# A change to a kernel

A Trainium2 kernel in raw Bass. Each change is traced through the code before it is run; then its result is given, and at the end why.

## The inputs

From the reference program:

~~~python
D_MODEL = 1024
BATCH = 1
SEQ = 512
DEPTH = 2
GRID_W = 64
CTX_LEN = 256
EPS = 1e-6
POOL_WINDOWS = (2, 4, 8, 16)
POOL_GROUPS = len(POOL_WINDOWS)
POOL_GROUP_DIM = D_MODEL // 8
POOL_WIDTH = POOL_GROUPS * POOL_GROUP_DIM
SGU_HEADS = 4
SGU_HEAD_DIM = D_MODEL // 8
SGU_WIDTH = SGU_HEADS * SGU_HEAD_DIM
CHUNK = 128
AB_IN = 2 * POOL_WIDTH + 3 * SGU_WIDTH
AB_MIX = POOL_WIDTH + SGU_WIDTH
FNET_HEADS = 4
FNET_HEAD_DIM = D_MODEL // 8
FNET_WIDTH = FNET_HEADS * FNET_HEAD_DIM
MLA_HEADS = 8
QK_NOPE = 64
QK_ROPE = 32
V_DIM = 64
Q_LORA = D_MODEL // 4
KV_LORA = D_MODEL // 8
MLA_WIDTH = MLA_HEADS * V_DIM
CD_IN = 2 * FNET_WIDTH + Q_LORA + KV_LORA + QK_ROPE + MLA_WIDTH
CD_MIX = FNET_WIDTH + MLA_WIDTH
ROPE_AXIS = QK_ROPE // 2
ROPE_BASE = 10000.0
Q_BLOCK = 128
ALPHA = (2 * DEPTH) ** 0.25
BETA = (8 * DEPTH) ** -0.25
N_EVEN = (DEPTH + 1) // 2
N_ODD = DEPTH // 2
CHUNK_2 = 64
HEAD_DIM = 64
N_HEADS_TOTAL = D_MODEL // HEAD_DIM
N_HEADS_B = N_HEADS_TOTAL // 4
def setup_inputs(seed=0):
    out = dict(first_inputs(seed))
    for name, value in second_inputs(seed + 1).items():
        if name != "x":
            out[name + "_2"] = value
    return out
def setup_inputs(seed=0):
    import zlib
    import numpy as np
    out = dict(_drawn_inputs(seed))
    spreads = {}
    factors = {'ctx': 8.0,
     'c_ctx': 5.279,
     'ab_b_mod': 8.0,
     'ab_pool_scale': 8.0,
     'ab_sgu_b': 8.0,
     'cd_b_mod': 8.0,
     'cd_q_norm': 8.0,
     'cd_kv_norm': 8.0,
     'cd_w_q_up': 6.632,
     'diff_lambda_k1_2': 8.0,
     'rel_bias_2': 2.681}
    for name, (base, spread) in spreads.items():
        noise = np.random.default_rng([zlib.crc32(name.encode()), seed]).standard_normal(out[name].shape)
        drawn = base * np.exp(spread * noise) if base else spread * noise
        out[name] = __import__('jax').numpy.asarray(drawn.astype(out[name].dtype))
    for name, factor in factors.items():
        out[name] = (out[name] * factor).astype(out[name].dtype)
    return out
~~~

## The kernel

This version passes the check below. Parts that the changes do not touch are left out, as marked.

~~~python
from contextlib import ExitStack
import math
import numpy as np
import concourse.bass as bass
from concourse import mybir
F32 = mybir.dt.float32
F32R = mybir.dt.float32r
ACT = mybir.ActivationFunctionType
ALU = mybir.AluOpType
AX = mybir.AxisListType
P = 128
D = 1024
KT = D // P
L = 512
LC = 256
LA = L + LC
NT = L // P
NC = LC // P
BANK = 512
EPS = 1e-6
DEPTH = 2
ALPHA = (2 * DEPTH) ** 0.25
POOL_WINDOWS = (2, 4, 8, 16)
HALO = 8
FF = 2816
FT = FF // P
NOPE, ROPE, HEADS = 64, 32, 8
QK = NOPE + ROPE
NEG = -1e30
CW = 256
VECS = [("ab_b_mod", 24), ("cd_b_mod", 24), ("c", 8), ("c_ctx", 8), ("ab_pool_scale", 4),
        ("cd_q_norm", 2), ("cd_kv_norm", 1), ("ffn1_pre_g_2", 16), ("mix_pre_g_2", 16),
        ("ffn2_pre_g_2", 16)]
VOFF = {}
for _n, _k in VECS:
    VOFF[_n] = sum(k for m, k in VECS[:[n for n, _ in VECS].index(_n)])
NVEC = sum(k for _, k in VECS)
class Engine:
    def __init__(self, sem):
        self.sem, self.count, self.queue, self.seen = sem, 0, [], {}
    def wait(self, marks):
        for sem, value in marks:
            if value > self.seen.get(id(sem), 0):
                self.seen[id(sem)] = value
                self.queue.append(lambda eng, s=sem, v=value: eng.wait_ge(s, v))
    def op(self, build, after=(), mark=True):
        self.wait(after)
        if not mark:
            self.queue.append(build)
            return None
        self.count += 1
        self.queue.append(lambda eng, b=build, s=self.sem: b(eng).then_inc(s, 1))
        return (self.sem, self.count)
    def now(self):
        return [(self.sem, self.count)] if self.count else []
class Slot:
    def __init__(self, *tiles):
        self.tiles, self.free = tiles, []
class Ring:
    def __init__(self, slots):
        self.slots, self.at = slots, 0
    def take(self):
        self.at += 1
        return self.slots[(self.at - 1) % len(self.slots)]
def build(nc, A, out):
    ctx = ExitStack()
    names = [0]
    def sem(name):
        return ctx.enter_context(nc.semaphore(name))
    def sb(scope, name, shape, dt=F32):
        names[0] += 1
        return scope.enter_context(nc.sbuf_tensor(f"{name}_{names[0]}", shape, dt))
    with ctx:
        pe, act, dve, pool = (Engine(sem(n)) for n in ("pe_done", "act_done", "dve_done", "pool_done"))
        sp = Engine(None)
        dma_sems = []
        def load(dst, src, after=(), s=None):
            if s is None:
                s = [sem(f"landed_{len(dma_sems)}"), 0]
                dma_sems.append(s)
            s[1] += 16
            sp.wait(after)
            sp.queue.append(lambda eng, s0=s[0]: eng.dma_start(dst, src).then_inc(s0, 16))
            return (s[0], s[1])
        psum = ctx.enter_context(nc.psum_tensor("psum", [P, 8 * BANK], F32))
        bank_free = {b: [] for b in range(8)}
        def bank(b, n=BANK, off=0):
            return psum[:, b * BANK + off:b * BANK + off + n]
        raw_ring = Ring([Slot(sb(ctx, "raw", [P, 2048]), [sem(f"raw_landed_{i}"), 0]) for i in range(2)])
        split_ring = Ring([Slot(sb(ctx, "w_hi", [P, 2048], F32R), sb(ctx, "w_lo", [P, 2048], F32R))
                           for _ in range(2)])
        X = sb(ctx, "X", [P, NT, D])
        main_hi = sb(ctx, "h_hi", [P, KT, L], F32R)
        main_lo = sb(ctx, "h_lo", [P, KT, L], F32R)
        cols = sb(ctx, "cols", [P, NVEC])
        ident = sb(ctx, "ident", [P, P])
        ones = sb(ctx, "ones", [P, P])
        half = sb(ctx, "minus_half", [P, 8])
        work_ring = Ring([Slot(sb(ctx, "work", [P, BANK])) for _ in range(3)])
        stat_ring = Ring([Slot(sb(ctx, "stat", [P, 32])) for _ in range(8)])
        def fence():
            marks = pe.now() + act.now() + dve.now() + pool.now()
            for e in (pe, act, dve, pool, sp):
                e.wait([m for m in marks if m[0] is not e.sem])
            for e in (act, dve, pool):
                e.wait(e.now())
            return marks
        plan = []
        def kview(t, nk):
            return t[:, :].rearrange("p (k n) -> p k n", k=nk)
        def add_cols(w, c0, n, split=True):
            plan.append((w[:, c0:c0 + n].rearrange("(k p) n -> p k n", p=P), KT, n, split))
        def add_rows(w, r0):
            plan.append((w[r0:r0 + 2 * P, :].rearrange("(k p) n -> p k n", p=P), 2, D, True))
        def add_down(w, rows):
            for r in range(0, rows, 2 * P):
                add_rows(w, r)
        LATE_MOD = [("ab_w_mod", c0) for c0 in range(2 * D, 3 * D, CW)] + [("cd_w_mod", c0) for c0 in range(0, 3 * D, CW)]
        MODS_BEHIND = (2, 2, 2, 2, 2, 2, 1, 1, 1, 1)
        for ch in range(10):
            add_cols(A["ab_w_in"][0], ch * CW, CW)
            for w, c0 in LATE_MOD[sum(MODS_BEHIND[:ch]):sum(MODS_BEHIND[:ch + 1])]:
                add_cols(A[w][0], c0, CW, split=False)
        add_down(A["ab_w_out"][0], D)
        add_down(A["ab_w_out"][0], D)
        for c0, n in ((0, 256), (256, 256), (512, 256), (768, 256), (1024, 256), (1280, 160), (1440, 256), (1696, 256)):
            add_cols(A["cd_w_in"][0], c0, n)
        for c0 in (0, 256):
            plan.append((A["cd_fnet_w"][0][:, c0:c0 + 256].rearrange("(k p) n -> p k n", p=P), 4, 256, True))
        add_down(A["cd_w_out"][0], D)
        MIX_CHUNKS = [(1920, 256), (2176, 256), (2432, 256), (2688, 256), (2944, 128), (0, 256), (256, 256), (512, 256),
                      (768, 256), (1024, 128), (1152, 256), (1408, 256), (1664, 256)]
        for layer in range(DEPTH):
            for f in (1, 2):
                if f == 2:
                    for c0, n in MIX_CHUNKS:
                        add_cols(A["w_in_2"][layer], c0, n)
                    add_down(A["w_out_2"][layer], D)
                for c0 in range(0, FF, CW):
                    add_cols(A[f"ffn{f}_w_gate_2"][layer], c0, CW)
                    add_cols(A[f"ffn{f}_w_up_2"][layer], c0, CW)
                add_down(A[f"ffn{f}_w_down_2"][layer], FF)
        class Chunk:
            pass
        raws = []
        consumed = [False] * len(plan)
        at = {"prepared": 0}
        ready_chunks, in_use = [], []
        def top_up():
            while len(raws) < len(plan) and (len(raws) < 2 or consumed[len(raws) - 2]):
                src, nk, n, _ = plan[len(raws)]
                slot = raw_ring.take()
                dst = slot.tiles[0][:, 0:nk * n].rearrange("p (k n) -> p k n", k=nk)
                raws.append((slot, load(dst, src, slot.free, slot.tiles[1])))
        def prepare_chunk():
            i = at["prepared"]
            if i >= len(plan):
                return
            at["prepared"] += 1
            _, nk, n, split = plan[i]
            raw_slot, landed = raws[i]
            raw = raw_slot.tiles[0]
            c = Chunk()
            c.index, c.nk, c.n, c.split = i, nk, n, split
            w = nk * n
            if split:
                slot = split_ring.take()
                hi, lo = slot.tiles
                made_hi = act.op(lambda e: e.activation(hi[:, 0:w], raw[:, 0:w], ACT.Copy),
                                 [landed] + slot.free)
                made_lo = dve.op(lambda e: e.tensor_tensor(lo[:, 0:w], raw[:, 0:w], hi[:, 0:w].bitcast(F32),
                                                           ALU.subtract), [landed, made_hi] + slot.free)
                raw_slot.free = [made_lo]
                consumed[i] = True
                c.slot, c.ready = slot, [made_lo, made_hi]
                c.hi = hi[:, 0:w].rearrange("p (k n) -> p k n", k=nk)
                c.lo = lo[:, 0:w].rearrange("p (k n) -> p k n", k=nk)
            else:
                c.slot, c.ready = raw_slot, [landed]
                c.raw = raw[:, 0:w].rearrange("p (k n) -> p k n", k=nk)
            top_up()
            ready_chunks.append(c)
        def release(count=None):
            for c in in_use[:count]:
                c.slot.free = pe.now() if c.split else pe.now() + dve.now()
                consumed[c.index] = True
            del in_use[:count]
            top_up()
        def next_chunk(beside=False):
            if not beside:
                release()
            if not ready_chunks:
                prepare_chunk()
            c = ready_chunks.pop(0)
            in_use.append(c)
            if not beside and not ready_chunks:
                prepare_chunk()
            return c
        rot = Ring(list(range(8)))
        def take1():
            return rot.take()
        def take2():
            if rot.at % 2:
                rot.take()
            b = rot.take()
            rot.take()
            return b
        def tokens(h, k, off, n):
            return h[0][:, k, off:off + n] if off < L else h[1][:, k, off - L:off - L + n]
        def mm(o, lhsT, rhs, start, stop, after=(), mark=False):
            return pe.op(lambda e: e.matmul(o, lhsT, rhs, start=start, stop=stop, skip_group_check=True), after, mark)
        def mm3(o, st_hi, st_lo, mv_hi, mv_lo, start, stop, after=(), mark=False):
            mm(o, st_hi, mv_hi, start, False, after)
            mm(o, st_hi, mv_lo, False, False)
            return mm(o, st_lo, mv_hi, False, stop, (), mark)
        def tt(eng, o, a, b, op, after=()):
            return eng.op(lambda e: e.tensor_tensor(o, a, b, op), after)
        def ts(o, a, s1, s2, op0, op1, after=()):
            if op1 is None:
                return dve.op(lambda e: e.tensor_scalar(o, a, s1, None, op0), after)
            return dve.op(lambda e: e.tensor_scalar(o, a, s1, s2, op0, op1), after)
        def stt(o, a, s, b, op0, op1, after=()):
            return dve.op(lambda e: e.scalar_tensor_tensor(out=o, in0=a, scalar=s, in1=b, op0=op0, op1=op1), after)
        def actv(o, a, func, after=(), **kw):
            return act.op(lambda e: e.activation(o, a, func, **kw), after)
        def split_pair(hi, lo, src, after):
            made_hi = actv(hi, src, ACT.Copy, after)
            made_lo = tt(dve, lo, src, hi.bitcast(F32), ALU.subtract, [made_hi] + list(after))
            return [made_hi, made_lo]
        def work(n=BANK):
            slot = work_ring.take()
            return slot, slot.tiles[0][:, 0:n]
        def stat():
            slot = stat_ring.take()
            return slot, slot.tiles[0]
        def rsqrt(o, a, n, scale, after, weight=1.0):
            biased = ts(a, a, scale / weight ** 2, EPS / weight ** 2, ALU.mult, ALU.add, after)
            return tt(pool, o, a, half[:, 0:n], ALU.pow, [biased, made_half])
# ... lines 239 to 252 left out
        bank_free[0] = [cols_in]
        vec_done = fence()
        vec_scope.close()
        def col(name, k, n=1):
            return cols[:, VOFF[name] + k:VOFF[name] + k + n]
        first = ExitStack()
        silu_c = sb(first, "silu_c", [P, KT, 2])
        mod = sb(first, "mod", [P, 24, 2])
        mod_cd = sb(first, "mod_odd", [P, 24, 2])
        scale1 = sb(first, "one_plus_scale", [P, KT, 2])
        gate_rows = sb(first, "gate_rows", [P, 2, D])
        mod_row_ring = Ring([Slot(sb(first, "mod_row", [2, CW])) for _ in range(2)])
        def mod_product(w, wait):
            b = take1()
            for k in range(KT):
                m = mm(psum[0:2, b * BANK:b * BANK + CW], silu_c[:, k, :], w[:, k, :], k == 0, k == KT - 1,
                       wait + silu_ready + bank_free[b], mark=k == KT - 1)
            slot = mod_row_ring.take()
            row = slot.tiles[0]
            d = actv(row[:, :], psum[0:2, b * BANK:b * BANK + CW], ACT.Copy, [m] + slot.free)
            bank_free[b] = [d]
            return slot, row, d, m
        def mod_turn(product, mod, bias_name, ch):
            slot, row, d, _ = product
            b = take1()
            for j in range(2):
                m = pe.op(lambda e, j=j: e.transpose(bank(b, 2, 2 * j), row[:, j * P:(j + 1) * P], ident[0:2, 0:2]),
                          [d] + bank_free[b], mark=True)
            slot.free = [m]
            d = tt(dve, mod[:, 2 * ch:2 * ch + 2, :], bank(b, 4).rearrange("p (j s) -> p j s", s=2),
                   col(bias_name, 2 * ch, 2).unsqueeze(2).broadcast_to([P, 2, 2]), ALU.add, [m])
            bank_free[b] = [d]
            return d
        def gate_row(s, after, mod):
            for h in range(2):
                b = take1()
                for j in range(4):
                    slot, diag = work(P)
                    d = ts(diag, ident[:, :], mod[:, 16 + 4 * h + j, s:s + 1], None, ALU.mult, None, list(after) + slot.free)
                    m = mm(bank(b, P, j * P), ones[:, :], diag, True, True, [d, made_ones] + bank_free[b], mark=True)
                    slot.free = [m]
                g = actv(gate_rows[:, s, h * BANK:(h + 1) * BANK], bank(b), ACT.Copy, [m])
                bank_free[b] = [g]
            return g
        def turn(src, dst_hi, dst_lo, off, scale, shift, after, banks=None):
            marks = []
            for h in range(2):
                b = banks[h] if banks else take1()
                for k in range(4):
                    m = pe.op(lambda e, k=k, h=h, b=b: e.transpose(bank(b, P, k * P), src[:, (4 * h + k) * P:(4 * h + k + 1) * P],
                                                                  ident[:, :]), list(after) + bank_free[b], mark=k == 3)
                slot, w = work()
                wv = w.rearrange("p (k n) -> p k n", k=4)
                pv = bank(b).rearrange("p (k n) -> p k n", k=4)
                if h == 0 and shift is not None:
                    for k in range(4):
                        d = actv(wv[:, k, :], pv[:, k, :], ACT.Identity, [m] + slot.free, scale=scale[:, k:k + 1], bias=shift[:, k:k + 1])
                    bank_free[b] = [d]
                    slot.free = split_pair(tokens(dst_hi, slice(0, 4), off, P), tokens(dst_lo, slice(0, 4), off, P), wv, [d])
                    marks += slot.free
                    continue
                d = tt(dve, wv, pv, scale[:, 4 * h:4 * h + 4].unsqueeze(2).broadcast_to([P, 4, P]), ALU.mult, [m] + slot.free)
                bank_free[b] = [d]
                if shift is not None:
                    d = tt(dve, wv, wv, shift[:, 4 * h:4 * h + 4].unsqueeze(2).broadcast_to([P, 4, P]), ALU.add, [d])
                ks = slice(4 * h, 4 * h + 4)
                slot.free = split_pair(tokens(dst_hi, ks, off, P), tokens(dst_lo, ks, off, P), wv, [d])
                marks += slot.free
            return marks
        def project(c, j, n, hi, lo, ranges, ready, sink, take=take1):
            for r, (off, width) in enumerate(ranges):
                b = take()
                for k in range(KT):
                    m = mm3(psum[0:n, b * BANK:b * BANK + width], c.hi[:, k, j:j + n], c.lo[:, k, j:j + n],
                            tokens(hi, k, off, width), tokens(lo, k, off, width), k == 0, k == KT - 1,
                            c.ready + list(ready) + bank_free[b], mark=k == KT - 1)
                bank_free[b] = sink(r, psum[0:n, b * BANK:b * BANK + width], m)
        def project_tokens(c, hi, lo, tiles, ready, sink, take=take1):
            for t_ in tiles:
                b = take()
                for k in range(KT):
                    m = mm3(bank(b, c.n), tokens(hi, k, t_ * P, P), tokens(lo, k, t_ * P, P),
                            c.hi[:, k, :], c.lo[:, k, :], k == 0, k == KT - 1,
                            c.ready + list(ready) + bank_free[b], mark=k == KT - 1)
                bank_free[b] = sink(t_, bank(b, c.n), m)
        def down(nk, hi, lo, offs, ready, sink, follow=None):
            def part(c, ch, i, mark):
                for h in range(2):
                    b = 2 * i + h
                    for kk in range(2):
                        k = 2 * ch + kk
                        m = mm3(bank(b), tokens(hi, k, offs[i], P), tokens(lo, k, offs[i], P),
                                c.hi[:, kk, h * BANK:(h + 1) * BANK], c.lo[:, kk, h * BANK:(h + 1) * BANK],
                                k == 0, k == nk - 1, c.ready + list(ready[i]) + bank_free[b],
                                mark=mark and h == 1 and kk == 1)
                return m
            chunks, n = nk // 2, len(offs)
            for ch in range(chunks - 2):
                c = next_chunk()
                for i in range(n):
                    part(c, ch, i, ch < 1 or i == n - 1)
            pair = [next_chunk(), next_chunk(beside=True)]
            part(pair[0], chunks - 2, 0, False)
            for i in range(n):
                if i == 0:
                    part(pair[0], chunks - 2, 1, n == 2)
                elif i > 1:
                    part(pair[0], chunks - 2, i, i == n - 1)
                if i == n - 1:
                    release(1)
                if i > 1 and follow:
                    follow(i - 2)
                if i == n - 1:
                    prepare_chunk()
                m = part(pair[1], chunks - 1, i, True)
                bank_free[2 * i] = bank_free[2 * i + 1] = sink(i, psum[:, 2 * i * BANK:(2 * i + 2) * BANK], m)
            release()
            prepare_chunk()
            rot.at = 0
        def residual_layer_norm(dst, y, grow, g_row, b_row, after):
            done = []
            for h in range(2):
                slot, w = work()
                sl = slice(h * BANK, (h + 1) * BANK)
                m = tt(dve, w, y[:, sl], grow[:, sl], ALU.mult, list(after) + slot.free)
                done.append(m)
                m = stt(dst[:, sl], dst[:, sl], ALPHA, w, ALU.mult, ALU.add, [m])
                slot.free = [m]
            slot, s_ = stat()
            for h in range(2):
                st_m = dve.op(lambda e, h=h: e.bn_stats(s_[:, 6 * h:6 * h + 6], dst[:, h * BANK:(h + 1) * BANK]), [m] + slot.free)
            agg = dve.op(lambda e: e.bn_aggr(s_[:, 12:14], s_[:, 0:12]), [st_m])
            r = rsqrt(s_[:, 14:15], s_[:, 13:14], 1, 1.0, [agg])
            nb = stt(s_[:, 15:16], s_[:, 12:13], -1.0, s_[:, 14:15], ALU.mult, ALU.mult, [r, agg])
            n = actv(dst, dst, ACT.Identity, [r, nb], scale=s_[:, 14:15], bias=s_[:, 15:16])
            slot.free = [n]
            g = tt(dve, dst, dst, g_row, ALU.mult, [n] + rows_ready)
            return done, tt(pool, dst, dst, b_row, ALU.add, [g] + rows_ready)
        ctx_scope, ab = ExitStack(), ExitStack()
        h_hi = (main_hi, sb(first, "ctx_hi", [P, KT, LC], F32R))
        h_lo = (main_lo, sb(first, "ctx_lo", [P, KT, LC], F32R))
        CTX = sb(ctx_scope, "CTX", [P, NC, D])
        mod_scope = ExitStack()
        mod_ring = Ring([Slot(sb(mod_scope, "mod_w", [P, KT, CW]), [sem(f"mod_w_landed_{i}"), 0]) for i in range(6)])
        mod_plan = [("ab_w_mod", c0) for c0 in range(0, 2 * D, CW)]
        mod_loads = []
        def load_mod():
            if mod_plan:
                w, c0 = mod_plan.pop(0)
                slot = mod_ring.take()
                src = A[w][0][:, c0:c0 + CW].rearrange("(k p) n -> p k n", p=P)
                mod_loads.append((slot, load(slot.tiles[0][:, :, :], src, slot.free + vec_done, slot.tiles[1])))
        for _ in range(6):
            load_mod()
        x_in = load(X[:, :, :], A["x"][0].rearrange("(t p) d -> p t d", p=P))
        ctx_in = load(CTX[:, :, :], A["ctx"][0].rearrange("(t p) d -> p t d", p=P))
        top_up()
        for s, name in enumerate(("c", "c_ctx")):
            silu_ready = [actv(silu_c[:, :, s], col(name, 0, 8), ACT.Silu, [cols_in])]
        product = None
        for ch in range(8):
            slot, landed = mod_loads.pop(0)
            before, product = product, mod_product(slot.tiles[0], [landed])
            slot.free = [product[3]]
            load_mod()
            if before:
                mod_turn(before, mod, "ab_b_mod", ch - 1)
        mod_ready = [mod_turn(product, mod, "ab_b_mod", 7)]
        mod_ready.append(ts(scale1[:, :, :], mod[:, 8:16, :], 1.0, None, ALU.add, None, mod_ready))
        h_ready = [[], []]
        for t_ in range(NT):
            h_ready[0] += turn(X[:, t_, :], h_hi, h_lo, t_ * P, scale1[:, :, 0], mod[:, 0:8, 0], [x_in] + mod_ready)
        mod_scope_done = fence()
        mod_scope.close()
        pooled_in = sb(ab, "pool_in", [P, 4, HALO * 3 + LA])
        silu_ga = sb(ab, "silu_ga", [P, 4, LA])
        u_gated = sb(ab, "u_gated", [P, 4, LA])
        v_norm = sb(ab, "v_norm", [P, 6, BANK])
        pool_w = sb(ab, "pool_w", [P, 4, P])
        sgu_w = v_norm[:, 5, :].rearrange("p (h j) -> p h j", h=4)
        sgu_wT = sb(ab, "sgu_wT", [P, 4, P])
        sgu_b = sb(ab, "sgu_b", [1, 4 * P])
        RANGES = ((0, L), (L, LC))
        PAD_OFF = (HALO, 2 * HALO + L)
        pool_w_in = load(pool_w[:, :, :], A["ab_pool_w"][0].rearrange("g c d -> c g d"), mod_scope_done)
        sgu_w_in = load(sgu_w[:, :, :], A["ab_sgu_w"][0].rearrange("h i j -> i h j"))
        sgu_b_in = load(sgu_b[:, :], A["ab_sgu_b"].rearrange("a h i -> a (h i)"))
        zeroed = pool.op(lambda e: e.memset(pooled_in[:, :, :], 0.0))
        for h in range(4):
            m = pe.op(lambda e, h=h: e.transpose(bank(7, P, h * P), sgu_w[:, h, :], ident[:, :]), [sgu_w_in] + bank_free[7], mark=h == 3)
        sgu_w_ready = dve.op(lambda e: e.tensor_copy(sgu_wT[:, :, :].rearrange("p h i -> p (h i)"), bank(7)), [m])
        bank_free[7] = [sgu_w_ready]
        a_marks, ga_marks, u_marks, v_marks = [], [], [], []
        sums = sb(ab, "window_sums", [P, 2, LA + 3 * HALO])
        inv_cnt = sb(ab, "inv_count", [P, LA])
        cnt_sem = [sem("inv_count_landed"), 0]
        pooled = []
        def pool_group(g, w):
            cnt_in = load(inv_cnt[:, :], A["k_inv_count"][g].partition_broadcast(P), pooled[-1:], s=cnt_sem)
            src, width, m = pooled_in[:, g, :], LA + 3 * HALO, a_marks + pooled[-1:]
            span, side = 1, 0
            while span < w:
                width -= span
                dst = sums[:, side, :]
                m = [tt(dve, dst[:, 0:width], src[:, 0:width], src[:, span:span + width], ALU.add, m)]
                src, side, span = dst, 1 - side, 2 * span
            for r, (off, n) in enumerate(RANGES):
                o, a = PAD_OFF[r] - w // 2, pooled_in[:, g, PAD_OFF[r]:PAD_OFF[r] + n]
                d = tt(dve, src[:, o:o + n], src[:, o:o + n], inv_cnt[:, off:off + n], ALU.mult, m + [cnt_in])
                d = tt(dve, a, src[:, o:o + n], a, ALU.subtract, [d])
                m = m + [d]
            pooled.append(d)
        late = [("ab_b_mod", mod, 8 + i) for i in range(4)] + [("cd_b_mod", mod_cd, i) for i in range(12)]
        sink_ch0 = []
        open_product = []
        turned_mods = []
        def close_product():
            if open_product:
                product, (name, dst, ch) = open_product.pop()
                turned_mods.append(mod_turn(product, dst, name, ch))
        for ch in range(10):
            for _ in range(MODS_BEHIND[ch - 1] if ch else 0):
                c = next_chunk()
                product = mod_product(c.raw, c.ready)
                close_product()
                open_product.append((product, late.pop(0)))
            if 3 <= ch < 7:
                pool_group(ch - 3, POOL_WINDOWS[ch - 3])
            c = next_chunk()
            if ch in (6, 7):
                def v_sink(t_, ps, m, ch=ch):
                    slot, s_ = stat()
                    for j in range(2):
                        o = 20 * j
                        a = dve.op(lambda e, j=j, o=o: e.bn_stats(s_[:, o:o + 6], ps[:, j * P:(j + 1) * P]), [m] + slot.free)
                        a = dve.op(lambda e, o=o: e.bn_aggr(s_[:, o + 6:o + 8], s_[:, o:o + 6]), [a])
                        r = rsqrt(s_[:, o + 8:o + 9], s_[:, o + 7:o + 8], 1, 1.0, [a])
                        hd = 2 * (ch - 6) + j
                        d = ts(v_norm[:, t_, hd * P:(hd + 1) * P], ps[:, j * P:(j + 1) * P], s_[:, o + 6:o + 7],
                               s_[:, o + 8:o + 9], ALU.subtract, ALU.mult, [r, a])
                    slot.free = [d]
                    v_marks.append(d)
                    return [d]
                project_tokens(c, h_hi, h_lo, range(6), h_ready[0] + h_ready[1], v_sink)
                close_product()
                continue
            for j in range(2):
                g = 2 * (ch % 2) + j
                if ch < 2:
                    def sink(r, ps, m, g=g):
                        d = actv(pooled_in[:, g, PAD_OFF[r]:PAD_OFF[r] + RANGES[r][1]], ps, ACT.Copy, [m, zeroed])
                        a_marks.append(d)
                        return [d]
                elif ch < 4:
                    def sink(r, ps, m, g=g):
                        o, n = RANGES[r]
                        d = actv(silu_ga[:, g, o:o + n], ps, ACT.Silu, [m])
                        ga_marks.append(d)
                        return [d]
                elif ch < 6:
                    def sink(r, ps, m, g=g):
                        o, n = RANGES[r]
                        d = actv(u_gated[:, g, o:o + n], ps, ACT.Copy, [m])
                        u_marks.append(d)
                        return [d]
                else:
                    def sink(r, ps, m, g=g):
                        o, n = RANGES[r]
                        slot, w = work(n)
                        s_ = actv(w, ps, ACT.Silu, [m] + slot.free)
                        d = tt(dve, u_gated[:, g, o:o + n], u_gated[:, g, o:o + n], w, ALU.mult, [s_] + u_marks)
                        slot.free = [d]
                        u_marks.append(d)
                        return [s_]
                if ch == 0:
                    sink_ch0.append(sink)
                project(c, j * P, P, h_hi, h_lo, RANGES[:1], h_ready[0], sink)
                if ch == j == 0:
                    for c_ in range(NC):
                        h_ready[1] += turn(CTX[:, c_, :], h_hi, h_lo, L + c_ * P, scale1[:, :, 1], mod[:, 0:8, 1], [ctx_in] + mod_ready)
                    continue
                if ch == 0:
                    project(c, 0, P, h_hi, h_lo, RANGES[1:], h_ready[1], lambda r, ps, m: sink_ch0[0](1, ps, m))
                project(c, j * P, P, h_hi, h_lo, RANGES[1:], h_ready[1], lambda r, ps, m, sink=sink: sink(1, ps, m))
                close_product()
        for _ in range(MODS_BEHIND[9]):
            c = next_chunk()
            open_product.append((mod_product(c.raw, c.ready), late.pop(0)))
        close_product()
        gates_ready = [gate_row(0, turned_mods[3:4], mod), gate_row(1, turned_mods[3:4], mod)]
        odd_ready = turned_mods[-1:]
        h_read = pe.now()
        mix_marks = []
        for g in range(4):
            for r, (off, n) in enumerate(RANGES):
                b = take1()
                q = mm(bank(b, n), pool_w[:, g, :], pooled_in[:, g, PAD_OFF[r]:PAD_OFF[r] + n], True, True,
                       [pooled[g], pool_w_in] + bank_free[b], mark=True)
                slot, wk = work(n)
                d = stt(wk, bank(b, n), col("ab_pool_scale", g), silu_ga[:, g, off:off + n], ALU.mult, ALU.mult, [q] + ga_marks + slot.free)
                bank_free[b] = [d]
                slot.free = split_pair(tokens(h_hi, g, off, n), tokens(h_lo, g, off, n), wk, [d] + h_read)
                mix_marks += slot.free
        for hd in range(4):
            for r, (off, n) in enumerate(RANGES):
                b = take1()
                for q in range(n // P):
                    ck = off // P + q
                    mm(bank(b, P, q * P), v_norm[:, ck, hd * P:(hd + 1) * P], sgu_wT[:, hd, :], True, False,
                       v_marks + [sgu_w_ready] + bank_free[b])
                    m = mm(bank(b, P, q * P), ones[0:1, :], sgu_b[0:1, hd * P:(hd + 1) * P], False, True, [sgu_b_in], mark=True)
                slot, wk = work(n)
                d = tt(dve, wk, bank(b, n), u_gated[:, hd, off:off + n], ALU.mult, [m] + u_marks + slot.free)
                bank_free[b] = [d]
                slot.free = split_pair(tokens(h_hi, 4 + hd, off, n), tokens(h_lo, 4 + hd, off, n), wk, [d] + h_read)
                mix_marks += slot.free
        fence()
        ab.close()
        tail = ExitStack()
        g_row = sb(tail, "g_row", [P, D])
        b_row = sb(tail, "b_row", [P, D])
        row_sems = [[sem("g_row_landed"), 0], [sem("b_row_landed"), 0]]
        rows_ready = [load(g_row[:, :], A["ab_ln_g"][0].partition_broadcast(P), pe.now() + dve.now() + act.now(), s=row_sems[0]),
                      load(b_row[:, :], A["ab_ln_b"][0].partition_broadcast(P), s=row_sems[1])]
        x_marks, c_marks = [], []
        def x_sink(i, y, m):
            done, ready = residual_layer_norm(X[:, i, :], y, gate_rows[:, 0, :], g_row[:, :], b_row[:, :], [m] + gates_ready)
            x_marks.append(ready)
            return done
        scale_odd = sb(tail, "one_plus_scale_odd", [P, KT, 2])
        odd_ready.append(ts(scale_odd[:, :, :], mod_cd[:, 8:16, :], 1.0, None, ALU.add, None, odd_ready))
        h_ready = []
        def x_follow(i):
            h_ready.extend(turn(X[:, i, :], h_hi, h_lo, i * P, scale_odd[:, :, 0], mod_cd[:, 0:8, 0],
                                [x_marks[i]] + odd_ready, (2 * i, 2 * i + 1)))
        def c_follow(i):
            h_ready.extend(turn(CTX[:, i, :], h_hi, h_lo, L + i * P, scale_odd[:, :, 1], mod_cd[:, 0:8, 1],
                                [c_marks[i]] + odd_ready, (2 * i, 2 * i + 1)))
        def c_sink(i, y, m):
            done, ready = residual_layer_norm(CTX[:, i, :], y, gate_rows[:, 1, :], g_row[:, :], b_row[:, :], [m] + gates_ready)
            c_marks.append(ready)
            return done
        down(KT, h_hi, h_lo, [L + t_ * P for t_ in range(NC)], [mix_marks] * NC, c_sink)
        c_follow(0)
        c_follow(1)
        down(KT, h_hi, h_lo, [t_ * P for t_ in range(NT)], [mix_marks] * NT, x_sink, x_follow)
        x_follow(2)
        x_follow(3)
        gates_ready = [gate_row(0, odd_ready + x_marks, mod_cd)]
        fence()
        tail.close()
        ctx_scope.close()
        cd = ExitStack()
        silu_dg = sb(cd, "silu_dgate", [P, 4, L])
        cqT = sb(cd, "cqT", [P, 2, L])
        ckvT = sb(cd, "ckvT", [P, LA])
        krT = sb(cd, "krT", [P, LA])
        q_up = sb(cd, "q_up", [P, 2, HEADS * QK])
        kv_up = sb(cd, "kv_up", [P, D])
        rope_c = sb(cd, "rope_cos", [QK, L])
        rope_s = sb(cd, "rope_sin", [QK, L])
        swap = sb(cd, "rope_swap", [QK, QK])
        fourier = ExitStack()
        f_in = sb(fourier, "f_in", [P, 4, L])
        silu_fg = sb(fourier, "silu_fgate", [P, 4, L])
        dft_d = sb(fourier, "dft_d", [P, 2 * P])
        dft_l = sb(fourier, "dft_l", [P, 4, 2, L])
        cs_ring = Ring([Slot(sb(fourier, "f_cs", [P, NT, 2 * P])) for _ in range(2)])
        spec_hi, spec_lo = main_hi[:, 4:8, :], main_lo[:, 4:8, :]
        dft_in = [load(dft_d[:, :], A["k_dft_d"], pe.now() + dve.now() + act.now()), load(dft_l[:, :, :, :], A["k_dft_l"].rearrange("(t p) s l -> p t s l", p=P))]
        f_marks, fg_marks, dg_marks, lat_marks = [], [], [], []
        mla_in = [load(q_up[:, :, :], A["cd_w_q_up"][0].rearrange("(k p) n -> p k n", p=P), pe.now() + dve.now() + act.now()),
                  load(kv_up[:, :], A["cd_w_kv_up"][0]), load(rope_c[:, :], A["k_rope_cos"]),
                  load(rope_s[:, :], A["k_rope_sin"]), load(swap[:, :], A["k_rope_swap"])]
        def rope(t_, after):
            b = take1()
            o = psum[0:QK, b * BANK:(b + 1) * BANK]
            m = mm(o, swap[:, :], t_[0:QK, 0:L], True, True, list(after) + mla_in + bank_free[b], mark=True)
            slot, w = work()
            d = tt(dve, w[0:QK, :], o, rope_s[:, :], ALU.mult, [m] + slot.free)
            bank_free[b] = [d]
            d2 = tt(dve, t_[0:QK, 0:L], t_[0:QK, 0:L], rope_c[:, :], ALU.mult, [m])
            d = tt(dve, t_[0:QK, 0:L], t_[0:QK, 0:L], w[0:QK, :], ALU.add, [d, d2])
            slot.free = [d]
            return d
        behind = []
        def turn_behind(turn_next=None):
            if behind:
                behind.pop()()
            if turn_next:
                behind.append(turn_next)
        for ch in range(8):
            c = next_chunk()
            if ch == 4:
                def q_sink(t_, ps, m):
# ... lines 648 to 653 left out
                    def turn_q():
                        b = take1()
                        for k in range(2):
                            q = pe.op(lambda e, k=k: e.transpose(bank(b, P, k * P), w[:, k * P:(k + 1) * P], ident[:, :]),
                                      [d] + bank_free[b], mark=True)
                        ws.free = [q]
                        for k in range(2):
                            d2 = ts(cqT[:, k, t_ * P:(t_ + 1) * P], bank(b, P, k * P), col("cd_q_norm", k), None, ALU.mult, None, [q])
                        bank_free[b] = [d2]
                        lat_marks.append(d2)
                    turn_behind(turn_q)
                    return [d]
                project_tokens(c, h_hi, h_lo, range(NT), h_ready, q_sink)
                continue
            if ch == 5:
                def kv_sink(t_, ps, m):
# ... lines 670 to 676 left out
                    def turn_kv():
                        b = take1()
                        pe.op(lambda e: e.transpose(bank(b, P), w[:, 0:P], ident[:, :]), [d, d3] + bank_free[b], mark=False)
                        q = pe.op(lambda e: e.transpose(psum[0:QK, b * BANK + P:b * BANK + 2 * P], w[:, 64:160], ident[:, :]))
                        ws.free = [q]
                        d2 = ts(ckvT[:, t_ * P:(t_ + 1) * P], bank(b, P), col("cd_kv_norm", 0), None, ALU.mult, None, [q])
                        d4 = dve.op(lambda e: e.tensor_copy(krT[0:QK, t_ * P:(t_ + 1) * P], psum[0:QK, b * BANK + P:b * BANK + 2 * P]), [q])
                        bank_free[b] = [d4]
                        lat_marks.extend([d2, d4])
# ... lines 686 to 689 left out
            for j in range(2):
                g = 2 * (ch % 2) + j
                def sink(r, ps, m, g=g, ch=ch):
                    if ch < 2:
                        d = actv(f_in[:, g, :], ps, ACT.Copy, [m])
                        f_marks.append(d)
                    elif ch < 4:
                        d = actv(silu_fg[:, g, :], ps, ACT.Silu, [m])
                        fg_marks.append(d)
                    else:
                        d = actv(silu_dg[:, g, :], ps, ACT.Silu, [m])
                        dg_marks.append(d)
                    return [d]
# ... lines 703 to 706 left out
        mix_marks, spec_marks = [], []
        def over_features(hd):
            slot = cs_ring.take()
            marks = []
            for t_ in range(NT):
                b = take1()
                m = mm(bank(b, 256), f_in[:, hd, t_ * P:(t_ + 1) * P], dft_d[:, :], True, True, f_marks + dft_in + bank_free[b], mark=True)
                d = actv(slot.tiles[0][:, t_, :], bank(b, 256), ACT.Copy, [m] + slot.free)
                bank_free[b] = [d]
                marks.append(d)
            return slot, marks
# ... lines 718 to 731 left out
        for ch in range(2):
# ... lines 733 to 754 left out
        for t_ in range(6):
# ... lines 756 to 761 left out
        SC = QK ** -0.5
        o_marks = []
        def head_keys(hd):
            slot = head_ring.take()
            kT, qT = slot.tiles
            for off, n in RANGES:
                b = take1()
                m = mm(psum[0:NOPE, b * BANK:b * BANK + n], kv_up[:, hd * P:hd * P + NOPE], ckvT[:, off:off + n], True, True,
                       lat_marks + mla_in + bank_free[b], mark=True)
                k_up = actv(kT[0:NOPE, off:off + n], psum[0:NOPE, b * BANK:b * BANK + n], ACT.Copy, [m] + slot.free)
                bank_free[b] = [k_up]
            heads[hd] = [slot, kT, qT, [k_up] + shared_keys]
        def head_queries(hd):
            slot, _, qT, ready = heads[hd]
            b = take1()
            for k in range(2):
                m = mm(psum[0:QK, b * BANK:(b + 1) * BANK], q_up[:, k, hd * QK:(hd + 1) * QK], cqT[:, k, :], k == 0, k == 1,
                       bank_free[b], mark=True)
            q = actv(qT[:, :], psum[0:QK, b * BANK:(b + 1) * BANK], ACT.Copy, [m] + slot.free)
            bank_free[b] = [q]
            ready.append(q)
        def head_rope(hd):
            heads[hd][3].append(rope(heads[hd][2], heads[hd][3][-1:]))
# ... lines 785 to 819 left out
        def mla_values(it, hd, t_):
            pt, ready, sslot, s_, rc = it
            b = take1()
            for k in range(6):
                m = mm(bank(b, 64), pt.tiles[0][:, k * P:(k + 1) * P], v_all[:, k, hd * 64:(hd + 1) * 64], k == 0, k == 5,
                       ready + v_marks + bank_free[b], mark=True)
            pt.free = [m]
            d = ts(o_tok[:, t_, hd * 64:(hd + 1) * 64], bank(b, 64), s_[:, 3:4], None, ALU.mult, None, [m, rc])
            bank_free[b] = [d]
            sslot.free = [d]
            o_marks.append(d)
# ... lines 831 to 841 left out
        for t_ in range(NT):
# ... lines 843 to 858 left out
        free = pe.now() + dve.now() + act.now()
# ... lines 860 to 862 left out
        HALVES = ((0, L // 2), (L // 2, L // 2))
# ... lines 864 to 888 left out
        def follow_with(g_name, layer, x_new, ready):
            def follow(i):
                ready[i] += rms_turn(g_name, layer, i, x_new[i], (2 * i, 2 * i + 1))
            return follow if g_name else None
        def first_groups(groups, ready, follow):
            for half in range(2):
                marks = ready[2 * half] + ready[2 * half + 1]
                for n, (c, j, sink) in enumerate(groups):
                    project(c, j, P, h_hi, h_lo, HALVES[half:half + 1], marks, sink(half))
                    if half == 0 and n in (1, 2):
                        follow(n + 1)
                    if half == 1 and n == 1:
                        release(1)
                        prepare_chunk()
        x_marks, ready = [], [[] for _ in range(NT)]
        follow = follow_with("ffn1_pre_g_2", 0, x_marks, ready)
# ... lines 905 to 911 left out
        def residual_rms(weight, g_ready, x_new):
            def sink(i, y, m):
                (slot, s_), ws = stat(), wide_ring.take()
                wide = ws.tiles[0]
                sq = actv(wide[:, :], y, ACT.Square, [m] + ws.free + slot.free, accum_out=s_[:, 0:1])
                r = rsqrt(s_[:, 1:2], s_[:, 0:1], 1, 1.0 / D, [sq], weight)
                d = stt(wide[:, :], y, s_[:, 1:2], post_g[:, :], ALU.mult, ALU.mult, [r, sq, g_ready])
                slot.free = [d]
                x_new[i] = tt(dve, X[:, i, :], X[:, i, :], wide[:, :], ALU.add, [d])
                ws.free = [x_new[i]]
                return [sq, d]
            return sink
        post_sem = [sem("post_g_landed"), 0]
        def ffn(f, layer, ready, follow, post_free, next_g, next_layer):
            scope = ExitStack()
            act_hi = sb(scope, "ff_hi", [P, FT, L], F32R)
            act_lo = sb(scope, "ff_lo", [P, FT, L], F32R)
            marks, gates = [], []
            def gate_sink(r, ps, m):
                slot, w = work(ps.shape[-1])
                d = actv(w, ps, ACT.Silu, [m] + slot.free)
                gates.append((slot, w, d))
                return [d]
            def up_sink(k, off, n):
                def sink(r, ps, m):
                    slot, w, s_ = gates.pop(0)
                    d = tt(dve, w, w, ps, ALU.mult, [m, s_])
                    slot.free = split_pair(act_hi[:, k, off:off + n], act_lo[:, k, off:off + n], w, [d])
                    marks.extend(slot.free)
                    return [d]
                return sink
# ... lines 943 to 959 left out
        def mixing(layer, ready, follow, post_free):
# ... lines 961 to 981 left out
            SW = 1280
            stick_ring = Ring([Slot(sb(sc, "softplus", [P, SW]), sb(sc, "log_weights", [P, SW])) for _ in range(2)])
            marks = {n: [] for n in "abc"}
            def put(dst, name, scale, off=0, n=L):
                def sink(r, ps, m):
                    d = actv(dst[:, off:off + n], ps, ACT.Copy, [m], scale=scale)
                    marks[name].append(d)
                    return [d]
                return sink
# ... lines 991 to 1061 left out
            def b_weights(maps, sslot, s_):
                (slot0, w0_, ex0), (slot1, w1_, ex1) = maps
                rc = [dve.op(lambda e, o=o: e.reciprocal(s_[:, o + 3:o + 4], s_[:, o + 2:o + 3]), [ex])
                      for o, ex in ((0, ex0), (4, ex1))]
                d = tt(dve, s_[:, 8:9], s_[:, 7:8], lam_s[:, 5:6], ALU.mult, rc + [lam_ready])
                d = ts(w1_, w1_, s_[:, 8:9], None, ALU.mult, None, [d, ex1])
                d = stt(w0_, w0_, s_[:, 3:4], w1_, ALU.mult, ALU.add, rc + [d, ex0])
                slot1.free, sslot.free = [d], [d]
                return slot0, d
# ... lines 1071 to 1081 left out
            def apply_values(kind, pt, ready, h, t_):
                b = soft_banks.take()
                v = v_a if kind == "a" else v_b
                for k in range(t_ + 1):
                    m = mm(bank(b, 64), pt.tiles[0][:, k * P:(k + 1) * P], v[:, k, h * 64:(h + 1) * 64], k == 0, k == t_,
                           [ready] + marks[kind] + bank_free[b], mark=k == t_)
                pt.free = [m]
                return b, m
# ... lines 1090 to 1130 left out
            def stick_abs(slot, ready):
                soft, z = slot.tiles
                a_ = actv(soft[:, :], z[:, :], ACT.Abs, ready)
                return actv(soft[:, :], soft[:, :], ACT.Exp, [a_], scale=-1.0)
            def stick_log(slot, ready):
                soft = slot.tiles[0]
                return actv(soft[:, :], soft[:, :], ACT.Ln, [ready], bias=1.0)
            def stick_mask(slot, a_):
                soft, z = slot.tiles
                d = stt(soft[:, :], z[:, :], 0.0, soft[:, :], ALU.max, ALU.add, [a_])
                for kt in range(NT):
                    o = starts[kt]
                    dm = tt(dve, soft[:, o:o + P], soft[:, o:o + P], strict[:, 0, :], ALU.mult, [d, in_])
                    da = tt(dve, z[:, o:o + P], z[:, o:o + P], strict[:, 1, :], ALU.add, [d])
                return [dm, da]
# ... lines 1146 to 1192 left out
            def projection():
                for c0, n in MIX_CHUNKS[2:]:
                    c = next_chunk()
                    v = [x for x in values if x[0] <= c0 < x[1]]
                    if v:
                        lo_, _, dst, name = v[0]
                        def v_sink(t_, ps, m, dst=dst, name=name, at_=c0 - lo_, n=n):
                            d = actv(dst[:, t_, at_:at_ + n], ps, ACT.Copy, [m])
                            marks[name].append(d)
                            return [d]
# ... lines 1203 to 1272 left out
        for t_ in range(NT):
# ... lines 1274 to 1277 left out
        def play(engine, eng):
            for step in engine.queue:
                step(eng)
# ... lines 1281 to 1320 left out
def kernel(**inputs):
# ... lines 1322 to 1331 left out
    A = {n: nc.dram_tensor(f"in_{n}", a.shape, mybir.dt.from_np(a.dtype), kind="ExternalInput").ap()
         for n, a in arrays.items()}
    out = nc.dram_tensor("out_x", (1, L, D), F32, kind="ExternalOutput").ap()
# ... lines 1335 to 1338 left out
~~~

## The check

Each version is built for the chip and then run in the instruction-level simulator with its race detector on. The run must end, and the outputs must be finite and agree with the reference within bounds. A version can fail by a data race, a semaphore race, a deadlock, NaN or inf, wrong values, a read of memory that it has not written, or a refusal by the build. The simulator fills memory that was never written with NaN and refuses most reads of bytes that still belong to an earlier tile.

## Change 1, to the kernel above

~~~diff
--- before.py
+++ after.py
@@ -116,10 +116,10 @@
             for r in range(0, rows, 2 * P):
                 add_rows(w, r)
         LATE_MOD = [("ab_w_mod", c0) for c0 in range(2 * D, 3 * D, CW)] + [("cd_w_mod", c0) for c0 in range(0, 3 * D, CW)]
-        MODS_BEHIND = (2, 2, 2, 2, 2, 2, 1, 1, 1, 1)
         for ch in range(10):
             add_cols(A["ab_w_in"][0], ch * CW, CW)
-            for w, c0 in LATE_MOD[sum(MODS_BEHIND[:ch]):sum(MODS_BEHIND[:ch + 1])]:
+            if ch > 5:
+                w, c0 = LATE_MOD[6 + ch]
                 add_cols(A[w][0], c0, CW, split=False)
         add_down(A["ab_w_out"][0], D)
         add_down(A["ab_w_out"][0], D)
@@ -335,7 +335,7 @@
                             c.hi[:, k, :], c.lo[:, k, :], k == 0, k == KT - 1,
                             c.ready + list(ready) + bank_free[b], mark=k == KT - 1)
                 bank_free[b] = sink(t_, bank(b, c.n), m)
-        def down(nk, hi, lo, offs, ready, sink, follow=None):
+        def down(nk, hi, lo, offs, ready, sink, follow=None, between=None):
             def part(c, ch, i, mark):
                 for h in range(2):
                     b = 2 * i + h
@@ -351,6 +351,8 @@
                 c = next_chunk()
                 for i in range(n):
                     part(c, ch, i, ch < 1 or i == n - 1)
+                if between:
+                    between(ch)
             pair = [next_chunk(), next_chunk(beside=True)]
             part(pair[0], chunks - 2, 0, False)
             for i in range(n):
@@ -438,10 +440,6 @@
         sgu_w_in = load(sgu_w[:, :, :], A["ab_sgu_w"][0].rearrange("h i j -> i h j"))
         sgu_b_in = load(sgu_b[:, :], A["ab_sgu_b"].rearrange("a h i -> a (h i)"))
         zeroed = pool.op(lambda e: e.memset(pooled_in[:, :, :], 0.0))
-        for h in range(4):
-            m = pe.op(lambda e, h=h: e.transpose(bank(7, P, h * P), sgu_w[:, h, :], ident[:, :]), [sgu_w_in] + bank_free[7], mark=h == 3)
-        sgu_w_ready = dve.op(lambda e: e.tensor_copy(sgu_wT[:, :, :].rearrange("p h i -> p (h i)"), bank(7)), [m])
-        bank_free[7] = [sgu_w_ready]
         a_marks, ga_marks, u_marks, v_marks = [], [], [], []
         sums = sb(ab, "window_sums", [P, 2, LA + 3 * HALO])
         inv_cnt = sb(ab, "inv_count", [P, LA])
@@ -470,12 +468,42 @@
             if open_product:
                 product, (name, dst, ch) = open_product.pop()
                 turned_mods.append(mod_turn(product, dst, name, ch))
+        late_slots = [Slot(t[:, 0:n, :].rearrange("p a b -> p (a b)")[:, 0:KT * CW], [sem(f"late_mod_landed_{i}"), 0])
+                      for i, (t, n) in enumerate(((u_gated, 3), (v_norm, 4)))]
+        late_slots = [late_slots[i % 2] for i in range(8)] + late_slots[1:] * 4
+        for slot in late_slots[0:2]:
+            slot.free = mod_scope_done
+        late_loads, late_full = [], []
+        def load_late():
+            n = len(late_loads)
+            if n < len(late_slots) and late_slots[n] not in late_full:
+                late_full.append(late_slots[n])
+                w, c0 = LATE_MOD[n]
+                slot = late_slots[n]
+                dst = slot.tiles[0].rearrange("p (k n) -> p k n", n=CW)
+                src = A[w][0][:, c0:c0 + CW].rearrange("(k p) n -> p k n", p=P)
+                late_loads.append((slot, dst, load(dst, src, slot.free, slot.tiles[1])))
+        def late_product(n):
+            slot, dst, landed = late_loads[n]
+            product = mod_product(dst, [landed])
+            slot.free = [product[3]]
+            late_full.remove(slot)
+            close_product()
+            open_product.append((product, late.pop(0)))
+            load_late()
+        load_late()
+        load_late()
         for ch in range(10):
-            for _ in range(MODS_BEHIND[ch - 1] if ch else 0):
+            if ch > 6:
                 c = next_chunk()
                 product = mod_product(c.raw, c.ready)
                 close_product()
                 open_product.append((product, late.pop(0)))
+            if ch == 1:
+                for h in range(4):
+                    m = pe.op(lambda e, h=h: e.transpose(bank(7, P, h * P), sgu_w[:, h, :], ident[:, :]), [sgu_w_in] + bank_free[7], mark=h == 3)
+                sgu_w_ready = dve.op(lambda e: e.tensor_copy(sgu_wT[:, :, :].rearrange("p h i -> p (h i)"), bank(7)), [m])
+                bank_free[7] = [sgu_w_ready]
             if 3 <= ch < 7:
                 pool_group(ch - 3, POOL_WINDOWS[ch - 3])
             c = next_chunk()
@@ -527,6 +555,8 @@
                 if ch == 0:
                     sink_ch0.append(sink)
                 project(c, j * P, P, h_hi, h_lo, RANGES[:1], h_ready[0], sink)
+                if ch < 6:
+                    late_product(2 * ch + j)
                 if ch == j == 0:
                     for c_ in range(NC):
                         h_ready[1] += turn(CTX[:, c_, :], h_hi, h_lo, L + c_ * P, scale1[:, :, 1], mod[:, 0:8, 1], [ctx_in] + mod_ready)
@@ -535,9 +565,8 @@
                     project(c, 0, P, h_hi, h_lo, RANGES[1:], h_ready[1], lambda r, ps, m: sink_ch0[0](1, ps, m))
                 project(c, j * P, P, h_hi, h_lo, RANGES[1:], h_ready[1], lambda r, ps, m, sink=sink: sink(1, ps, m))
                 close_product()
-        for _ in range(MODS_BEHIND[9]):
-            c = next_chunk()
-            open_product.append((mod_product(c.raw, c.ready), late.pop(0)))
+        c = next_chunk()
+        open_product.append((mod_product(c.raw, c.ready), late.pop(0)))
         close_product()
         gates_ready = [gate_row(0, turned_mods[3:4], mod), gate_row(1, turned_mods[3:4], mod)]
         odd_ready = turned_mods[-1:]
@@ -592,13 +621,11 @@
             done, ready = residual_layer_norm(CTX[:, i, :], y, gate_rows[:, 1, :], g_row[:, :], b_row[:, :], [m] + gates_ready)
             c_marks.append(ready)
             return done
-        down(KT, h_hi, h_lo, [L + t_ * P for t_ in range(NC)], [mix_marks] * NC, c_sink)
+        down(KT, h_hi, h_lo, [t_ * P for t_ in range(NT)], [mix_marks] * NT, x_sink, x_follow)
+        down(KT, h_hi, h_lo, [L + t_ * P for t_ in range(NC)], [mix_marks] * NC, c_sink, between=lambda ch: x_follow(2 + ch))
+        gates_ready = [gate_row(0, odd_ready + x_marks, mod_cd)]
         c_follow(0)
         c_follow(1)
-        down(KT, h_hi, h_lo, [t_ * P for t_ in range(NT)], [mix_marks] * NT, x_sink, x_follow)
-        x_follow(2)
-        x_follow(3)
-        gates_ready = [gate_row(0, odd_ready + x_marks, mod_cd)]
         fence()
         tail.close()
         ctx_scope.close()
~~~

### Trace

1. Hunks in order.
   - Plan: `MODS_BEHIND` is gone. Only ch 6..9 add one unsplit chunk, `LATE_MOD[6 + ch]`.
   - `down`: gains `between`, called after each of the first `chunks - 2` chunks.
   - The sgu transposes (bank 7, `sgu_w` = `v_norm[:, 5, :]`) are removed from before the loop.
   - New `late_slots` over `u_gated` and `v_norm`, two semaphores, `load_late`, `late_product`. The in-loop raw product is now under `ch > 6`, and the transposes move to `ch == 1`.
   - `late_product(2 * ch + j)` is added for ch < 6.
   - One raw product remains after the loop.
   - The X `down` now precedes the CTX `down`, with `x_follow(2)` and `x_follow(3)` in `between`. `gate_row` precedes `c_follow`.

2. Do the plan and its consumer agree? `LATE_MOD` has 4 + 12 = 16 entries. The plan runs w_in 0..6, mod 12, w_in 7, mod 13, w_in 8, mod 14, w_in 9, mod 15. The consumer takes w_in 0..6, then at ch = 7 a mod and w_in 7, and so on, with mod 15 after the loop. `late_product` runs for n = 0..11, and `late.pop(0)` gives entries 0..11 there and 12..15 to the raw chunks. Entry 12 is `("cd_b_mod", mod_cd, 8)` and `LATE_MOD[12]` is cd column 2048 = 8 * 256. They match, and no read of `MODS_BEHIND` is left in the printed lines.

3. Are raw loads present when a chunk is prepared? `prepare_chunk` of i reads `raws[i]`, which needs `consumed[i - 2]`. When it runs, i-2 has gone through `release()`. Split chunks set `consumed[i]` at preparation. Mod 12 (unsplit) is marked at the release made when w_in 7 is taken, before mod 13 is prepared. So the index exists.

4. `late_slots` length: the right side is evaluated on the old two-element list. It gives u,v,u,v,u,v,u,v and then `late_slots[1:] * 4` = four times v, 12 in all. Shapes: `u_gated[:, 0:3, :]` has 2304 columns, cut to 2048 = KT * CW. `v_norm[:, 0:4, :]` has exactly 2048. Row 5, which holds `sgu_w`, is not touched. Both operands are F32 in SBUF, legal for DMA and matmul.

5. The load queue by hand. Loads 0 (u) and 1 (v) go first, so `late_full` = [u, v]. Product 0 removes u and load 2 goes to u. Product 1 leads to load 3 in v. Product 6 (u) asks for load 8, whose slot v is still in `late_full`, so nothing is issued. Product 7 frees v and load 8 goes there. Products 8, 9, 10 each issue the next, up to load 11; product 11 issues none. Each `late_loads[n]` exists before `late_product(n)`.

6. Can two loads on one slot semaphore be in flight at once? Load k+1 on a slot waits on `slot.free = [product[3]]`, a PE mark of a matmul that comes after the wait on the earlier value. Values rise 16, 32, ..., each waited before the next increment. The Trainium skill's DMA page warns about two in-flight DMAs sharing one semaphore; here only one is in flight per semaphore.

7. First write into the new bytes: `u_gated` and `v_norm` take memory after `mod_scope.close()`, possibly that of the mod ring. `slot.free = mod_scope_done` for both slots orders the SP loads after every engine's earlier work, and the mod-ring DMAs were waited on by PE.

8. Does real data overwrite a staged weight early, or a late load overwrite real data? The last u read is product 6 at ch 3, and `u_gated` is first written at ch 4 by ACT after `[m]`, a later PE mark. The last v read is product 11 at ch 5, and `v_sink` first writes at ch 6 after a projection mark. The TensorE page states that matmuls complete in program order, so `m` covers the earlier product. Each load was waited on by its product, so no DMA remains outstanding.

9. Moved sgu transposes: these wait on `sgu_w_in` and `bank_free[7]`. Bank 7 is also in `rot`, but at the top of ch 1 every taken bank has had `bank_free` set by its sink, by `mod_product` or by `mod_turn`. `sgu_w_ready` replaces it and is read only after the loop. `v_norm` row 5 is overwritten at ch 6, behind later PE marks.

10. `mod_row_ring` has two slots. At ch 0, j = 0 the `continue` leaves product 0 open; at j = 1 product 1 takes slot 1 before turn 0 frees slot 0. Product 2 takes slot 0 with `slot.free = [m]` from turn 0. The tail of the branch closes product 1. Later each product is closed within its trip, and ch 6 and 7 close before `continue`. At most two are open.

11. Could SP block for ever, since late loads wait on PE ahead of weight loads? Every wait names a mark made earlier in program order, and every queue is filled in program order. No cycle can form.

12. Reordered `down`: KT = 8 gives 4 chunks, so `between` runs for ch 0 and 1, that is `x_follow(2)` on banks 4, 5 and `x_follow(3)` on banks 6, 7. CTX accumulates in banks 0..3 with groups open, so do transposes clear them? The PSUM page limits the clear to the written bank, and these are others. Banks 4..7 hold y until `bank_free` from `x_sink`, which `turn` waits on; banks 0..3 were released by `x_follow(0)` and `(1)`.

13. Does `turn` overwrite tokens still read? X rows live in `main_hi` and `main_lo`; `x_marks[i]` follows the last X matmul of tile i. CTX `down` reads only `ctx_hi` and `ctx_lo` (off >= L), written later by `c_follow` after `c_marks`. `pe.now()` at `release` covers the chunk because part i == n-1 is marked.

14. `gate_row(0, ...)` takes banks 0 and 1 (`rot.at = 0`), waiting on `bank_free` from `c_sink`. It overwrites `gate_rows[:, 0, :]` behind `x_marks`, while `c_sink` reads row 1. `c_follow(0)` then waits on `bank_free` = the ACT copies. The final `rot.at` is 2, as before.

15. Space: no tile is added, only two semaphores. Left-out lines cover other phases and do not bear on these.

16. Weighing: no fault was found. The riskiest access is the DMA staging in `v_norm` and `u_gated` before their real use, closed by `slot.free = [product[3]]` and by sinks waiting on later PE marks. The forecast is that the check passes.

Verdict before the run: it passes the check (chance of passing: 89 in 100).

### Result

The version passed the check.

## Why change 1 passed

A near version failed with a data race:

~~~text
RaceCondition: Single-core race (core 0)
READ(v_norm_45) without proper synchronization with prior op WRITE(v_norm_45) that updates late_mod_landed_1 to 80, but this READ only waited on late_mod_landed_1 >= 64. The prior op is SDMA packets on HWDGE queue of SP (qSPDynamicHW) engines 0,1,2,3,4,5,6,7,8,9,10,11,12,13,14,15 (#40 on engine 0).
Prior Instruction I-111 :  SP DMACopy out=[dt.float32@v_norm_45_set:[[3072, 128], [256, 8], [1, 256]]] in=[dt.float32@in_cd_w_mod_set+1024:[[3072, 128], [393216, 8], [1, 256]]] queue=qSPDynamicHW mode=Copy oob_is_err=True cce_op=AluOpType.bypass single_packet=False ant_dge_precooked=True  update:S[late_mod_landed_1]+=16
[cut]
~~~

From that version to this one:

~~~diff
--- before.py
+++ after.py
@@ -441,8 +441,4 @@
         sgu_b_in = load(sgu_b[:, :], A["ab_sgu_b"].rearrange("a h i -> a (h i)"))
         zeroed = pool.op(lambda e: e.memset(pooled_in[:, :, :], 0.0))
-        for h in range(4):
-            m = pe.op(lambda e, h=h: e.transpose(bank(7, P, h * P), sgu_w[:, h, :], ident[:, :]), [sgu_w_in] + bank_free[7], mark=h == 3)
-        sgu_w_ready = dve.op(lambda e: e.tensor_copy(sgu_wT[:, :, :].rearrange("p h i -> p (h i)"), bank(7)), [m])
-        bank_free[7] = [sgu_w_ready]
         a_marks, ga_marks, u_marks, v_marks = [], [], [], []
         sums = sb(ab, "window_sums", [P, 2, LA + 3 * HALO])
@@ -478,8 +474,9 @@
         for slot in late_slots[0:2]:
             slot.free = mod_scope_done
-        late_loads = []
+        late_loads, late_full = [], []
         def load_late():
             n = len(late_loads)
-            if n < len(late_slots):
+            if n < len(late_slots) and late_slots[n] not in late_full:
+                late_full.append(late_slots[n])
                 w, c0 = LATE_MOD[n]
                 slot = late_slots[n]
@@ -491,4 +488,5 @@
             product = mod_product(dst, [landed])
             slot.free = [product[3]]
+            late_full.remove(slot)
             close_product()
             open_product.append((product, late.pop(0)))
@@ -502,4 +500,9 @@
                 close_product()
                 open_product.append((product, late.pop(0)))
+            if ch == 1:
+                for h in range(4):
+                    m = pe.op(lambda e, h=h: e.transpose(bank(7, P, h * P), sgu_w[:, h, :], ident[:, :]), [sgu_w_in] + bank_free[7], mark=h == 3)
+                sgu_w_ready = dve.op(lambda e: e.tensor_copy(sgu_wT[:, :, :].rearrange("p h i -> p (h i)"), bank(7)), [m])
+                bank_free[7] = [sgu_w_ready]
             if 3 <= ch < 7:
                 pool_group(ch - 3, POOL_WINDOWS[ch - 3])
~~~

The weakest place is where the slots stop alternating. `late_slots` holds u,v,u,v,u,v,u,v and then four times v, so load 8 goes into `v_norm` right after load 7. Product 5 issues load 7. After product 6 (u), `load_late` asks for load 8 while product 7 has not yet been written. At that moment v's `slot.free` is still the mark of product 5, so it does not cover product 7's read.

The near version tested only `n < len(late_slots)`. There load 8 waits for product 5 alone and may overwrite load 7 under product 7. The message agrees: loads 1, 3, 5, 7 raise `late_mod_landed_1` to 64 and load 8 to 80. The READ waited for 64, and the prior write's source is `in_cd_w_mod_set+1024`, which is `LATE_MOD[8]`. The READ's instruction is cut from the message; it is likely a matmul of product 7.

In the passing version `late_slots[n] not in late_full` refuses load 8 after product 6. Product 7 sets `slot.free = [product[3]]`, runs `late_full.remove(slot)`, and only then issues load 8. The rule comes from the code: a slot's load may be built only after the product that reads its previous contents has set `slot.free`. A chip run of either version is not run.

The trace in hindsight. The forecast was right. Step 5 decided it: it ran the queue by hand and found product 6's request for load 8 refused because v is still in `late_full`, with product 7 issuing it. That is the hazard the near version hit. Step 6's values and wait rest on that guard.

Step 16 names `slot.free = [product[3]]` as the closing line. The near version has that line too, so by itself it does not close the hazard; step 5's guard does.

On recount one step is inexact: step 9 says that at the top of ch 1 every taken bank had `bank_free` set by its sink, by `mod_product` or by `mod_turn`, but the `turn` calls on `CTX` at ch 0 take four banks too. `turn` also sets `bank_free[b] = [d]`, so the step's conclusion stands. The pass settles, for the simulator, the doubts in steps 8, 9 and 12 about reuse of `v_norm` and `u_gated`, the moved transposes on bank 7, and the transposes beside open groups. Step 15's word that the left-out lines do not bear on these is not backed by printed lines; no other step leans on them.

To carry over. When prefetch loads move from alternating slots to one repeated slot, run the queue at the changeover and check that the reader of the slot's old contents has already set the free mark when the next load is built.
